# Retimed hooks in the step schedule: gate accumulation and read-back, Strassen left sums and splits, and the mLSTM numerator, normalise and transpose stages

A Trainium2 kernel in Tile, reviewed for correctness before it was run.

## The reference

~~~python
import math
import jax, jax.numpy as jnp
from jax import lax
import numpy as np
D_MODEL = 1024
BATCH = 1
SEQ = 256
DEPTH = 1
ATT_HEADS = 8
ATT_HEAD_DIM = D_MODEL // ATT_HEADS
ATT_WIDTH = ATT_HEADS * ATT_HEAD_DIM
MOBA_BLOCK = 256
MOBA_TOPK = 3
Q_CHUNK = 16
REL_BUCKETS = 32
REL_MAX_DIST = 128
ML_HEADS = 4
ML_HEAD_DIM = D_MODEL // ML_HEADS
ML_WIDTH = ML_HEADS * ML_HEAD_DIM
ML_CHUNK = 64
CONV_WIDTH = 4
EPS = 1e-6
NEG_INF = -1e30
SPLIT = [ATT_WIDTH] * 4 + [ML_WIDTH] * 5 + [ML_HEADS, ML_HEADS] + [D_MODEL, D_MODEL]
D_IN = sum(SPLIT)
SPLIT_IDX = tuple(int(i) for i in np.cumsum(SPLIT)[:-1])
kernel_name = 'moba_mlstm_gated_hybrid'
def _rmsnorm(x, w):
    xf = x.astype(jnp.float32)
    y = xf * lax.rsqrt(jnp.mean(xf * xf, axis=-1, keepdims=True) + EPS)
    return (y * w.astype(jnp.float32)).astype(x.dtype)
def _rel_bucket(dist):
    max_exact = REL_BUCKETS // 2
    n = jnp.maximum(dist, 0)
    nf = jnp.maximum(n, 1).astype(jnp.float32)
    large = max_exact + (jnp.log(nf / max_exact) / math.log(REL_MAX_DIST / max_exact)
                         * (REL_BUCKETS - max_exact)).astype(jnp.int32)
    large = jnp.minimum(large, REL_BUCKETS - 1)
    return jnp.where(n < max_exact, n, large)
def _moba_attention(q, k, v, rel_bias):
    B, H, S, d = q.shape
    nb = -(-S // MOBA_BLOCK)
    s_pad = nb * MOBA_BLOCK
    topk = min(MOBA_TOPK, nb)
    pad = ((0, 0), (0, 0), (0, s_pad - S), (0, 0))
    kp = jnp.pad(k, pad)
    vp = jnp.pad(v, pad)
    k_blocks = kp.reshape(B, H, nb, MOBA_BLOCK, d)
    v_blocks = vp.reshape(B, H, nb, MOBA_BLOCK, d)
    k_mean = jnp.mean(k_blocks.astype(jnp.float32), axis=3)
    bias_hb = rel_bias.T.astype(jnp.float32)
    scale = d ** -0.5
    bi = jnp.arange(B)[:, None, None, None]
    hi = jnp.arange(H)[None, :, None, None]
    hi5 = jnp.arange(H)[None, :, None, None, None]
    blk_ids = jnp.arange(nb)
    offs = jnp.arange(MOBA_BLOCK)
    def chunk(start):
        qc = lax.dynamic_slice_in_dim(q, start, Q_CHUNK, axis=2).astype(jnp.float32)
        qpos = start + jnp.arange(Q_CHUNK)
        qblk = start // MOBA_BLOCK
        gate = jnp.einsum('bhqd,bhnd->bhqn', qc, k_mean)
        gate = jnp.where(blk_ids < qblk, gate, NEG_INF)
        _, idx = lax.top_k(gate, topk)
        sel_ok = idx < qblk
        k_sel = k_blocks[bi, hi, idx]
        v_sel = v_blocks[bi, hi, idx]
        kpos_sel = idx[..., None] * MOBA_BLOCK + offs
        bias_sel = bias_hb[hi5, _rel_bucket(qpos[:, None, None] - kpos_sel)]
        logit_sel = jnp.einsum('bhqd,bhqkjd->bhqkj', qc, k_sel) * scale + bias_sel
        logit_sel = jnp.where(sel_ok[..., None], logit_sel, NEG_INF)
        logit_sel = logit_sel.reshape(B, H, Q_CHUNK, topk * MOBA_BLOCK)
        own_start = qblk * MOBA_BLOCK
        k_own = lax.dynamic_slice_in_dim(kp, own_start, MOBA_BLOCK, axis=2)
        v_own = lax.dynamic_slice_in_dim(vp, own_start, MOBA_BLOCK, axis=2)
        dist_own = qpos[:, None] - (own_start + offs)[None, :]
        bias_own = bias_hb[:, _rel_bucket(dist_own)]
        logit_own = jnp.einsum('bhqd,bhjd->bhqj', qc, k_own) * scale + bias_own
        logit_own = jnp.where(dist_own >= 0, logit_own, NEG_INF)
        p = jax.nn.softmax(jnp.concatenate([logit_sel, logit_own], axis=-1), axis=-1)
        p_sel = p[..., :topk * MOBA_BLOCK].reshape(B, H, Q_CHUNK, topk, MOBA_BLOCK)
        p_own = p[..., topk * MOBA_BLOCK:]
        o = (jnp.einsum('bhqkj,bhqkjd->bhqd', p_sel, v_sel)
             + jnp.einsum('bhqj,bhjd->bhqd', p_own, v_own))
        return o.astype(q.dtype)
    starts = jnp.arange(S // Q_CHUNK) * Q_CHUNK
    out = lax.map(chunk, starts)
    return jnp.moveaxis(out, 0, 2).reshape(B, H, S, d)
def _causal_dwconv(u, w, b):
    y = lax.conv_general_dilated(u, w[:, None, :].astype(u.dtype), (1,), [(CONV_WIDTH - 1, 0)],
                                 dimension_numbers=('NWC', 'WIO', 'NWC'),
                                 feature_group_count=u.shape[-1])
    return y + b.astype(u.dtype)
def _mlstm_chunkwise(q, k, v, ig, fg):
    B, NH, S, dh = q.shape
    L = ML_CHUNK
    nc = S // L
    def to_chunks(t):
        return jnp.moveaxis(t.reshape((B, NH, nc, L) + t.shape[3:]), 2, 0)
    logf = jax.nn.log_sigmoid(fg)
    causal = jnp.tril(jnp.ones((L, L), dtype=bool))
    def step(carry, xs):
        C, n, m = carry
        qc, kc, vc, igc, lfc = xs
        b = jnp.cumsum(lfc, axis=-1)
        log_d = jnp.where(causal, b[..., :, None] - b[..., None, :] + igc[..., None, :], -jnp.inf)
        m_t = jnp.maximum(b + m[..., None], jnp.max(log_d, axis=-1))
        d_mat = jnp.exp(log_d - m_t[..., None])
        inter = jnp.exp(b + m[..., None] - m_t)
        s = jnp.einsum('bhtd,bhsd->bhts', qc, kc) * d_mat
        num = (inter[..., None] * jnp.einsum('bhtd,bhde->bhte', qc, C)
               + jnp.einsum('bhts,bhse->bhte', s, vc))
        den = inter * jnp.einsum('bhtd,bhd->bht', qc, n) + jnp.sum(s, axis=-1)
        h = num / jnp.maximum(jnp.abs(den), jnp.exp(-m_t))[..., None]
        b_last = b[..., -1]
        w_log = b_last[..., None] - b + igc
        m_new = jnp.maximum(b_last + m, jnp.max(w_log, axis=-1))
        decay = jnp.exp(b_last + m - m_new)
        w_s = jnp.exp(w_log - m_new[..., None])
        C_new = decay[..., None, None] * C + jnp.einsum('bhs,bhsd,bhse->bhde', w_s, kc, vc)
        n_new = decay[..., None] * n + jnp.einsum('bhs,bhsd->bhd', w_s, kc)
        return (C_new, n_new, m_new), h
    init = (jnp.zeros((B, NH, dh, dh), jnp.float32),
            jnp.zeros((B, NH, dh), jnp.float32),
            jnp.zeros((B, NH), jnp.float32))
    _, hs = lax.scan(step, init, (to_chunks(q), to_chunks(k), to_chunks(v),
                                  to_chunks(ig), to_chunks(logf)))
    return jnp.moveaxis(hs, 0, 2).reshape(B, NH, S, dh)
def _hybrid_layer(x, c, w_ada, b_ada, norm_w, w_in, q_norm_w, k_norm_w, rel_bias, conv_w, conv_b,
                  b_igate, b_fgate, ml_norm_w, w_att_proj, w_ml_proj, w_out):
    B, S, _ = x.shape
    f32 = jnp.float32
    ada = c @ w_ada + b_ada
    shift, scale, gate = jnp.split(ada[:, None, :], 3, axis=-1)
    h = _rmsnorm(x, norm_w) * (1 + scale) + shift
    (qa, ka, va, za, qm, km, vm, zm, om, ig, fg, ga, gm) = jnp.split(h @ w_in, SPLIT_IDX, axis=-1)
    def heads(t, nh):
        return t.reshape(B, S, nh, -1).transpose(0, 2, 1, 3)
    def merge(t):
        return t.transpose(0, 2, 1, 3).reshape(B, S, -1)
    qa = _rmsnorm(heads(qa, ATT_HEADS), q_norm_w)
    ka = _rmsnorm(heads(ka, ATT_HEADS), k_norm_w)
    ya = merge(_moba_attention(qa, ka, heads(va, ATT_HEADS), rel_bias))
    ya = (ya * jax.nn.silu(za)) @ w_att_proj
    qk = jax.nn.silu(_causal_dwconv(jnp.concatenate([qm, km], axis=-1), conv_w, conv_b))
    qm, km = jnp.split(qk, 2, axis=-1)
    hm = _mlstm_chunkwise(heads(qm, ML_HEADS).astype(f32),
                          heads(km, ML_HEADS).astype(f32) * (ML_HEAD_DIM ** -0.5),
                          heads(vm, ML_HEADS).astype(f32),
                          (ig + b_igate).astype(f32).transpose(0, 2, 1),
                          (fg + b_fgate).astype(f32).transpose(0, 2, 1))
    hm = jax.nn.sigmoid(heads(om, ML_HEADS).astype(f32)) * hm
    hm = _rmsnorm(hm, ml_norm_w.reshape(ML_HEADS, 1, ML_HEAD_DIM))
    ym = (merge(hm).astype(x.dtype) * jax.nn.silu(zm)) @ w_ml_proj
    y = jax.nn.sigmoid(ga) * ya + jax.nn.sigmoid(gm) * ym
    return x + gate * (y @ w_out)
def setup_inputs(seed: int = 0) -> dict:
    key = jax.random.key(seed)
    ks = jax.random.split(key, 18)
    f32 = jnp.float32
    def nrm(k, shape, s):
        return jax.random.normal(k, shape, f32) * s
    D = D_MODEL
    return {
        'x': nrm(ks[0], (BATCH, SEQ, D), 1.0),
        'c': nrm(ks[1], (BATCH, D), 1.0),
        'w_ada': nrm(ks[2], (DEPTH, D, 3 * D), 0.5 * D ** -0.5),
        'b_ada': nrm(ks[3], (DEPTH, 3 * D), 0.02),
        'norm_w': 1.0 + nrm(ks[4], (DEPTH, D), 0.02),
        'w_in': nrm(ks[5], (DEPTH, D, D_IN), D ** -0.5),
        'q_norm_w': 1.0 + nrm(ks[6], (DEPTH, ATT_HEAD_DIM), 0.02),
        'k_norm_w': 1.0 + nrm(ks[7], (DEPTH, ATT_HEAD_DIM), 0.02),
        'rel_bias': nrm(ks[8], (REL_BUCKETS, ATT_HEADS), 0.5),
        'conv_w': nrm(ks[9], (DEPTH, CONV_WIDTH, 2 * ML_WIDTH), CONV_WIDTH ** -0.5),
        'conv_b': nrm(ks[10], (DEPTH, 2 * ML_WIDTH), 0.02),
        'b_igate': nrm(ks[11], (DEPTH, ML_HEADS), 0.1),
        'b_fgate': jnp.linspace(3.0, 6.0, ML_HEADS, dtype=f32)[None, :] + nrm(ks[12], (DEPTH, ML_HEADS), 0.1),
        'ml_norm_w': 1.0 + nrm(ks[13], (DEPTH, ML_WIDTH), 0.02),
        'w_att_proj': nrm(ks[14], (DEPTH, ATT_WIDTH, D), ATT_WIDTH ** -0.5),
        'w_ml_proj': nrm(ks[15], (DEPTH, ML_WIDTH, D), ML_WIDTH ** -0.5),
        'w_out': nrm(ks[16], (DEPTH, D, D), D ** -0.5),
    }
def reference(x, c, w_ada, b_ada, norm_w, w_in, q_norm_w, k_norm_w, rel_bias, conv_w, conv_b,
              b_igate, b_fgate, ml_norm_w, w_att_proj, w_ml_proj, w_out):
    for l in range(DEPTH):
        x = _hybrid_layer(x, c, w_ada[l], b_ada[l], norm_w[l], w_in[l], q_norm_w[l], k_norm_w[l],
                          rel_bias, conv_w[l], conv_b[l], b_igate[l], b_fgate[l], ml_norm_w[l],
                          w_att_proj[l], w_ml_proj[l], w_out[l])
    return x
_drawn_inputs = setup_inputs
def setup_inputs(seed=0):
    import zlib
    import numpy as np
    out = dict(_drawn_inputs(seed))
    spreads = {}
    factors = {'b_ada': 3.751,
     'norm_w': 8.0,
     'q_norm_w': 8.0,
     'k_norm_w': 8.0,
     'rel_bias': 2.821,
     'conv_b': 8.0,
     'b_igate': 8.0,
     'ml_norm_w': 8.0}
    for name, (base, spread) in spreads.items():
        noise = np.random.default_rng([zlib.crc32(name.encode()), seed]).standard_normal(out[name].shape)
        drawn = base * np.exp(spread * noise) if base else spread * noise
        out[name] = __import__('jax').numpy.asarray(drawn.astype(out[name].dtype))
    for name, factor in factors.items():
        out[name] = (out[name] * factor).astype(out[name].dtype)
    return out
~~~

## The kernel before

This version passed the check below.

Parts that the change does not touch are left out, as marked.

~~~python
import math
from contextlib import ExitStack
import concourse.bass as bass
import concourse.tile as tile
from concourse import mybir
from concourse._compat import with_exitstack
from concourse.masks import make_identity
F32 = mybir.dt.float32
F32R = mybir.dt.float32r
AF = mybir.ActivationFunctionType
OP = mybir.AluOpType
AX = mybir.AxisListType
D = 1024
S = 256
KT = 8
AH, AD = 8, 128
MH, MD = 4, 256
EPS = 1e-6
NEG = -1e30
BUCKETS = 32
RING, WS_AT = 1152, 80
COL = dict(qa=0, ka=1024, va=2048, za=3072, qm=4096, km=5120, vm=6144, zm=7168, om=8192,
           ig=9216, fg=9220, ga=9224, gm=10248)
D_IN = 11272
P_NW, P_SH, P_SC, P_GT, NPRM = 0, 8, 16, 24, 32
P_CB, P_CW, P_ML, P_QN, P_KN, P_G, NPRM2 = 0, 16, 80, 88, 89, 90, 91
P1_LOADS = "A0 W0 A1 W1 A2 W2 A3 W3 A4 W4 A5 W5 A6 W6 A7 W7".split()
P1_STEPS = ("R0 R1 R2 R3 K5 T0 t0 T1 T2 C0 w0 U0 H0 G0 B0 P0 x0 z0 y0 t2 B1 t1 L1 c1 a1 w1 k1 v0 Q0 q0 n0 T3 m0 "
            + "".join(f"b{k} i{k} U{k} j{k} G{k} x{k} " + ("t3 " if k == 2 else "") + f"L2 c{k + 1} z{k} y{k} a{k + 1} "
                      f"w{k + 1} k{k + 1} v{k} e{k} " for k in range(1, 7))
            + "b7 i7 U7 j7 G7 x7 z7 y7 v7 P7 Q7 q7 N7 M7").split()
WARM = 1
KX = 248
NR = 1536 + KX + 8
def rel_bucket_starts():
    first, ratio = BUCKETS // 2, math.log(128 / (BUCKETS // 2))
    out = []
    for dist in range(S):
        if dist < first:
            out.append(dist)
        else:
            out.append(min(first + int(math.log(dist / first) / ratio * (BUCKETS - first) + 1e-9),
                           BUCKETS - 1))
    return out
@with_exitstack
def tile_hybrid(ctx: ExitStack, tc: tile.TileContext, x, c, params, params2, rel_t, w_row, ada_mod, ada_gate,
                w_in, w_att_proj, w_ml_proj, w_out, out):
    nc = tc.nc
    PS = bass.MemoryType.PSUM
# ... lines 50 to 55 left out
    consts = ctx.enter_context(tc.tile_pool(name="consts", bufs=1))
    rawp = ctx.enter_context(tc.tile_pool(name="rawp", bufs=6))
    dram = ctx.enter_context(tc.tile_pool(name="dram", bufs=1, space=bass.MemoryType.DRAM))
    ctx.enter_context(tc.manual_schedule())
    ident = consts.tile([128, 128], F32, name="ident")
    ones = consts.tile([128, 128], F32, name="ones")
    prm = consts.tile([128, NPRM], F32, name="prm")
    prm2 = consts.tile([128, NPRM2], F32, name="prm2")
    relT = consts.tile([AH, BUCKETS], F32, name="relT")
    rvec = consts.tile([AH, 384], F32, name="rvec")
    hTh = consts.tile([128, KT, S], F32R, name="hTh")
    hTl = consts.tile([128, KT, S], F32R, name="hTl")
    Ab = consts.tile([128, KT], F32, name="Ab")
    Bb = consts.tile([128, KT], F32, name="Bb")
    b1 = consts.tile([128, KT], F32, name="b1")
    mhalf = consts.tile([128, 16], F32, name="mhalf")
    qns = consts.tile([128, 1], F32, name="qns")
    ssx = consts.tile([128, 2], F32, name="ssx")
    rsx = consts.tile([128, 2], F32, name="rsx")
    rvd = dram.tile([32, AH, 384], F32, name="rvd")
    bgt = prm2[:36, P_G:P_G + 1]
    p1 = ExitStack()
    ph = p1.enter_context(tc.tile_pool(name="ph1", bufs=1, reuse_waits="tile"))
    pp = p1.enter_context(tc.tile_pool(name="ps1", bufs=1, space=PS))
    xt = ph.tile([128, 2, D], F32, name="xt")
    xnT = ph.tile([128, KT, S], F32, name="xnT")
# ... lines 82 to 92 left out
    def load_ada(k):
        t = ph.tile([128, 2, D], F32, name="adat", bufs=4)
# ... lines 95 to 97 left out
    def load_row(k):
        t = rawp.tile([128, 2048], F32, name="raw")
        for c0, c1 in ((0, 512), (512, NR)) if k < 4 else ((0, NR),):
            nc.sync.dma_start(t[:, c0:c1], w_row[k, :, c0:c1])
        wrow[k] = t
# ... lines 103 to 107 left out
    def modulation_sum(k, s):
        if s:
            sums[k] = ph.tile([128, 2], F32, name="sums", bufs=2)
# ... lines 111 to 117 left out
    def modulate(k, parts="ij"):
# ... lines 119 to 123 left out
        hf[k] = ph.tile([128, S], F32, name="hf", bufs=2)
# ... lines 125 to 127 left out
    def split_hi(k, c0, c1, copy=nc.scalar.copy):
        if k not in wsp:
            wsp[k] = (ph.tile([128, NR], F32R, name="wrh", bufs=3), ph.tile([128, NR], F32R, name="wrl", bufs=3))
# ... lines 131 to 135 left out
    def mm_row(k, ch, passes=(0, 1, 2)):
        h, l = wsp[k]
        n = 512 if ch < 3 else NR - 1536
        cs = slice(ch * 512, ch * 512 + n)
        ops = ((hTh, h), (hTl, h), (hTh, l)) if ch else ((hTh, h), (hTh, l), (hTl, h))
        for i in passes:
            a, b = ops[i]
# ... lines 143 to 147 left out
    def next_loads(n):
        while n and lp[0] < len(P1_LOADS):
            (load_ada if P1_LOADS[lp[0]][0] == "A" else load_row)(int(P1_LOADS[lp[0]][1]))
            lp[0] += 1
            n -= 1
    next_loads(4)
    diag = ph.tile([128, 2, 128], F32, name="diag")
    sq = ph.tile([128, 2, D], F32, name="sq")
    cb = ph.tile([128, D], F32, name="cb")
    pp.tile([128, 512], F32, name="aux1")
    pp.tile([128, 1024], F32, name="pm1")
    pp.tile([128, 512], F32, name="pg")
    pw = pp.tile([128, 2, 512], F32, name="warm", tag="pm0")
# ... lines 161 to 164 left out
    pc = [pp.tile([128, 512], F32, name="pc0", tag="pg"), pp.tile([128, D], F32, name="pc1", tag="pm2")]
# ... lines 166 to 180 left out
    def x_transposes(kp):
        pa = pp.tile([128, 2, 256], F32, name="xps", tag=("pm1", "aux1", "pg", "aux1")[kp])
# ... lines 183 to 192 left out
    def open_banks(last):
        if last:
            pm[3] = pp.tile([128, 2, NR - 1536], F32, name="pg")
        for i in () if last else (0, 1, 2):
            pm[i] = pp.tile([128, 2, 512], F32, name=f"pm{i}", tag=f"pm{i}")
    def some(*what):
        return lambda k: [mm_row(k, ch, (i,)) for ch, i in what]
    def rel_prep(part):
        bk = rel_bucket_starts()
        for b in range(8 * part, 8 * part + 8):
            ds_ = [d for d in range(S) if bk[d] == b]
            m0, m1 = 255 - max(ds_), 255 - min(ds_) + 1
            nc.gpsimd.tensor_copy(rvec[:, m0:m1], relT[:, b:b + 1].to_broadcast([AH, m1 - m0]))
    def late_params():
# ... lines 207 to 211 left out
    for step in P1_STEPS:
# ... lines 213 to 215 left out
        else:
            dict(C=modulation, H=modulate, R=rel_prep, K=keep_clock, T=x_transposes, t=x_copy, B=open_banks,
                 w=lambda k: split_hi(k, 0, 512), x=lambda k: split_hi(k, 512, 1024), y=lambda k: split_hi(k, 1024, NR),
                 U=lambda k: split_low(k, nc.vector, 0, 512), z=lambda k: split_low(k, nc.vector, 512, 1024),
# ... lines 220 to 222 left out
                 P=lambda k: mm_row(k, 0), Q=lambda k: mm_row(k, 1, (0, 1)), q=lambda k: mm_row(k, 1, (2,)),
                 N=lambda k: mm_row(k, 2), M=lambda k: mm_row(k, 3),
# ... lines 225 to 228 left out
    STRASSEN = ('zm', 'om')
    def seg(kind, src, c0, name, stat=None):
        if name in STRASSEN:
            chunks.append(dict(kind="str", src=src, c0=c0, half=0, n=512, name=name, stat=stat))
            return
# ... lines 234 to 237 left out
    seg("ws", win, COL["za"], "za")
    seg("ws", win, COL["qm"], "qm")
    seg("ws", win, COL["km"], "km")
    seg("ws", watt, 0, "att", "ya")
    seg("tok", win, COL["zm"], "zm")
    seg("tok", win, COL["vm"], "vm")
    seg("tok", win, COL["om"], "om")
    seg("ws", win, COL["ga"], "ga")
    seg("ws", win, COL["gm"], "gm")
    seg("ws", wml, 0, "ml", "ym")
    seg("tok", wout, 0, "out", "y")
    NCH = len(chunks)
    C, step0, owner = {}, [], []
    for i, ch in enumerate(chunks):
        C[ch["name"], ch["half"]] = i
        step0.append(len(owner))
        owner.extend([i] * (14 if ch["kind"] == "str" else 4))
    NG = len(owner)
    for nm in STRASSEN:
        C[nm, 1] = C[nm, 0]
    def start(name, half=0):
        return step0[C[name, half]]
    def done(name, half):
        return step0[C[name, half]] + (14 if name in STRASSEN else 4)
    loads = []
    raw_of = {}
# ... lines 264 to 267 left out
    def raw_tile():
        return rawp.tile([128, 2048], F32, name="raw")
# ... lines 270 to 290 left out
    NSINGLE = 3
    GSEG = ("gm", "gm", "ml", "ml")
    gate_loads = []
    blocks = {}
    for i, ch in enumerate(chunks):
        if i < NSINGLE:
            for q in range(2):
# ... lines 298 to 305 left out
        elif ch["half"] == 0:
            for _ in range(GSEG.count(ch["name"])):
                gate_loads.append(add_load(mk_pair(ada_gate, 0, len(gate_loads))))
            for kp in range(4):
# ... lines 310 to 325 left out
    hl = ctx.enter_context(tc.tile_pool(name="hl", bufs=1, reuse_waits="tile"))
    ps = ctx.enter_context(tc.tile_pool(name="ps", bufs=1, space=PS, reuse_waits="tile"))
    SL = {}
    FREE = {'s2': 112, 's1': 96, 's4': 48}
    def free(tag):
        if tag in FREE:
            hl.tile([128, FREE.pop(tag)], F32, name="free_" + tag, bufs=1)
    def slot(tag, shape, dt, name):
        free(tag)
        return hl.tile(shape, dt, name=name, tag=tag, bufs=1)
    def aux(shape):
        return ps.tile(shape, F32, name="aux", bufs=4)
    whl = {}
    HB = 5
    pool_lo = set()
    for nm in ("qm", "km"):
        for hf in range(2):
            pool_lo.update((done(nm, hf) + 3, done(nm, hf) + 4))
    def split(g, between=()):
        ch = chunks[owner[g]]
        if ch["kind"] == "str":
            j = g - step0[owner[g]]
            w = form(ch["name"], j // 2)[:, 2 * (j % 2):2 * (j % 2) + 2]
        else:
            li, ks, cs = raw_of[g]
            w = rawt[li][:, ks, cs]
        n = ch["n"]
        at0 = WS_AT if ch["kind"] == "ws" else 0
        h = hl.tile([128, RING], F32R, name="wh", bufs=HB)[:, at0:at0 + 1024].rearrange("p (k n) -> p k n", k=2)[:, :, 0:n]
        l = hl.tile([128, RING], F32R, name="wl", bufs=HB)[:, at0:at0 + 1024].rearrange("p (k n) -> p k n", k=2)[:, :, 0:n]
        nc.scalar.copy(h, w)
        for fn, a in between:
            fn(*a)
        e = nc.gpsimd if g in pool_lo else nc.vector
        e.tensor_tensor(l, w, h.bitcast(F32), op=OP.subtract)
        whl[g] = (h, l)
# ... lines 362 to 366 left out
    T = {}
    def block(name, r, h):
        return rawt[blocks[name, r, h]]
    def form(name, p):
        if p in (4, 5):
            return T["t1" if p == 4 else "t4", name]
        return block(name, *((0, 0), (0, 1), (1, 0), (0, 0), None, None, (1, 1))[p])
    def sum_forms(name, which, u):
        us = slice(2 * u, 2 * u + 2)
        if which in (1, 4) and u == 0:
            T[f"t{which}", name] = slot("bias" if which == 1 else "s3", [128, 4, 512], F32, f"t{which}")
        o, a, b = {1: ("t1", (0, 0), (0, 1)), 3: ((0, 1), (0, 1), (1, 1)), 2: ((0, 0), "t1", (1, 1)),
                   4: ("t4", (0, 0), (1, 0))}[which]
        o, a, b = ((T[i, name] if isinstance(i, str) else block(name, *i))[:, us] for i in (o, a, b))
        nc.vector.tensor_tensor(o, a, b, op=OP.add)
    def left_sums():
        Sh = hl.tile([128, 48 + 4 * 512], F32R, name="Sh")[:, 48:].rearrange("p (s k m) -> p s k m", s=4, k=4)
        Sl = hl.tile([128, 4 * 512], F32R, name="Sl").rearrange("p (s k m) -> p s k m", s=4, k=4)
# ... lines 385 to 393 left out
        T["Sh"], T["Sl"], T["lsum"] = Sh, Sl, r
    def left_split(i):
        nc.scalar.copy(T["Sh"][:, i], T["lsum"][:, i])
        nc.gpsimd.tensor_tensor(T["Sl"][:, i], T["lsum"][:, i], T["Sh"][:, i].bitcast(F32), op=OP.subtract)
# ... lines 398 to 403 left out
    def str_evac(ci, p):
        ch, (ba, bb) = chunks[ci], mmt[ci]
        put = PIECE[ch["name"]]
        if p == 0:
            T["pa"] = hl.tile([128, 2, 512], F32, name="pa", tag="scr", bufs=2)
# ... lines 409 to 413 left out
        elif p == 3:
            T["pu"] = hl.tile([128, 2, 512], F32, name="pu", tag="scr", bufs=2)
# ... lines 416 to 420 left out
        elif p == 5:
            nc.vector.tensor_tensor(T["pa"][:, 0], ba[:, 1], T["pu"][:, 0], op=OP.add)
            put(T["pa"][:, 0], 1, 0)
        else:
            nc.vector.tensor_tensor(T["pu"][:, 0], bb[:, 0], T["pu"][:, 0], op=OP.subtract)
            put(T["pu"][:, 0], 0, 1)
# ... lines 427 to 430 left out
    def put_om(v, t, h):
        if "om" not in T:
            T["om"] = slot("s2", [128, 2, D], F32, "omt")
        nc.scalar.activation(T["om"][:, t, h * 512:h * 512 + 512], v, AF.Sigmoid)
    def put_vm(v, t, h):
        if "vm" not in T:
# ... lines 437 to 443 left out
    PIECE = dict(zm=put_zm, om=put_om, vm=put_vm)
    def qk_evac(ps_t, which, half, c0=0, n=512):
        if which + "t" not in T:
            T[which + "t"] = slot("s0" if which == "q" else "s1", [128, 2, 2, 512], F32, which + "t")
            T[which + "T"] = slot("s2" if which == "q" else "s3", [128, AH, S], F32, which + "T")
        nc.scalar.copy(T[which + "t"][:, half, :, c0:c0 + n], ps_t[:, :, 0:n])
    def qk_ms(which, half):
        sqt = hl.tile([128, 2, 512], F32, name="sqt", tag="scr", bufs=2)
        nc.scalar.activation(sqt, T[which + "t"][:, half], AF.Square)
        ms = hl.tile([128, 8], F32, name="ms", bufs=4)
# ... lines 454 to 460 left out
    def qk_T(which, half):
        tok, dst = T[which + "t"], T[which + "T"]
        sc = qns if which == "q" else prm2[:, P_KN:P_KN + 1]
        for h0 in (4 * half, 4 * half + 2):
            pa = aux([128, 2, 256])
# ... lines 466 to 470 left out
    def bias_read():
        L = 384
# ... lines 473 to 479 left out
    def gates_evac():
        gt = hl.tile([128, 2, 2, 32], F32, name="gt")
# ... lines 482 to 484 left out
    def gates_0():
        G = slot("s6", [36, 8, S], F32, "G")
# ... lines 487 to 492 left out
    def gates_1():
        G = T["G"]
# ... lines 495 to 501 left out
    def gates_2():
        G = T["G"]
        nc.scalar.activation(G[f, 3], G[f, 2], AF.Ln)
    def gates_3():
        G = T["G"]
# ... lines 507 to 510 left out
    def gates_copy():
        G = T["G"]
        nc.scalar.copy(G[0:4, 1], G[f, 5])
    def gates_4():
        G = T["G"]
        nc.vector.tensor_tensor_scan(G[0:4, 3], G[0:4, 1], G[0:4, 2], 0.0, op0=OP.add, op1=OP.add)
        GE = hl.tile([36, S], F32, name="GE")
        T["GE"] = GE
        nc.gpsimd.memset(GE, 0.0)
        nc.vector.tensor_tensor(GE[0:4], G[0:4, 0], G[0:4, 3], op=OP.subtract)
        nc.vector.tensor_tensor_scan(G[0:4, 4], GE[0:4], GE[0:4], 0.0, op0=OP.max, op1=OP.max)
    def gates_5():
        G = T["G"]
# ... lines 524 to 526 left out
        T["md"] = dram.tile([4, S], F32, name="md")
        nc.sync.dma_start(T["md"], G[0:4, 5])
    def gates_6():
        NM = hl.tile([128, MH, 384], F32, name="NM")
# ... lines 531 to 534 left out
    def gates_7():
        NM = T["NM"]
# ... lines 537 to 540 left out
    def gates_T():
# ... lines 542 to 544 left out
        gc = hl.tile([128, 2, 36], F32, name="gc")
        nc.vector.tensor_copy(gc, pa[:, :, 0:36])
        T["gc"] = gc
    def gates_D():
        DT = T["NM"]
# ... lines 550 to 552 left out
    def att_qk(h):
# ... lines 554 to 559 left out
        P = hl.tile([128, 384], F32, name="P", bufs=3)
        st = hl.tile([128, 4], F32, name="st", bufs=3)
# ... lines 562 to 576 left out
    def att_PT(h):
        P = T["P", h][0]
# ... lines 579 to 583 left out
    def att_av(h0):
# ... lines 585 to 595 left out
        yf = hl.tile([128, 2, 256], F32, name="yf", tag="scr", bufs=2)
# ... lines 597 to 604 left out
    def ev_za(pt, half):
        if half == 0:
            T["za"] = slot("s0", [128, AH, S], F32, "zat")
        nc.scalar.activation(T["za"][:, 4 * half:4 * half + 4], pt, AF.Silu)
    def conv(pt, half, nm, q):
        if nm not in T:
            T[nm] = slot("s3" if nm == "qm" else "s0", [128, KT, S], F32, nm + "T")
        base = (0 if nm == "qm" else 8) + 4 * half
        ii = (2 * q, 2 * q + 1)
        def col(r):
            return prm2[:, r:r + 1]
        for i in ii:
            nc.scalar.activation(T[nm][:, 4 * half + i], pt[:, i], AF.Identity, scale=col(P_CW + 48 + base + i),
                                 bias=col(P_CB + base + i))
        for j in (2, 1, 0):
            sh = 3 - j
            for i in ii:
                d = T[nm][:, 4 * half + i, sh:]
                nc.vector.scalar_tensor_tensor(d, pt[:, i, :S - sh], col(P_CW + 16 * j + base + i), d,
                                               op0=OP.mult, op1=OP.add)
    def conv_silu(half, nm, q):
        d = T[nm][:, 4 * half + 2 * q:4 * half + 2 * q + 2]
        nc.scalar.activation(d, d, AF.Silu)
    def ev_att(pt, half):
        if half == 0:
            T["att"] = slot("s4", [128, KT, S], F32, "attT")
        nc.scalar.copy(T["att"][:, 4 * half:4 * half + 4], pt)
    def ev_zm(pt, half):
        if half == 0:
            T["zm"] = slot("s1", [128, 2, D], F32, "zmt")
        nc.scalar.activation(T["zm"][:, :, half * 512:half * 512 + 512], pt, AF.Silu)
    def ev_vm(pt, half):
        if half == 0:
            T["vm"] = slot("s0", [128, 2, MH, MD + 2], F32R, "vaug")
            T["vml"] = slot("s6", [128, 2, MH, MD], F32R, "vml")
            nc.gpsimd.tensor_copy(T["vm"][:, :, :, MD:MD + 2],
                                  ones[:, 0:16].rearrange("p (t h n) -> p t h n", t=2, h=MH))
        v, hs = pt.rearrange("p t (h d) -> p t h d", d=MD), slice(2 * half, 2 * half + 2)
        nc.scalar.copy(T["vm"][:, :, hs, 0:MD], v)
        nc.vector.tensor_tensor(T["vml"][:, :, hs], v, T["vm"][:, :, hs, 0:MD].bitcast(F32), op=OP.subtract)
    def ev_om(pt, half):
        if half == 0:
            T["om"] = slot("s2", [128, 2, D], F32, "omt")
        nc.scalar.activation(T["om"][:, :, half * 512:half * 512 + 512], pt, AF.Sigmoid)
    def ev_ga(pt, half):
        if half == 0:
            T["ga"] = slot("s5", [128, KT, S], F32, "gat")
        v = T["ga"][:, 4 * half:4 * half + 4]
        nc.scalar.activation(v, pt, AF.Sigmoid)
        nc.gpsimd.tensor_tensor(v, v, T["att"][:, 4 * half:4 * half + 4], op=OP.mult)
    def ev_gm(pt, half):
        if half == 0:
            T["gm"] = slot("s1", [128, KT, S], F32, "gmt")
        nc.scalar.activation(T["gm"][:, 4 * half:4 * half + 4], pt, AF.Sigmoid)
    def ev_ml(pt, half):
        if half == 0:
            T["yh"], T["yl"] = hTh, hTl
        for q in range(2):
            ks = slice(4 * half + 2 * q, 4 * half + 2 * q + 2)
            yf = hl.tile([128, 2, 256], F32, name="yf", tag="scr", bufs=2)
            nc.vector.tensor_tensor(yf, pt[:, 2 * q:2 * q + 2], T["gm"][:, ks], op=OP.mult)
            nc.vector.tensor_tensor(yf, yf, T["ga"][:, ks], op=OP.add)
            nc.scalar.copy(T["yh"][:, ks], yf)
            nc.vector.tensor_tensor(T["yl"][:, ks], yf, T["yh"][:, ks].bitcast(F32), op=OP.subtract)
    def ml_scores(h):
        qm, km = T["qm"], T["km"]
        pa = aux([128, 384])
        for kt in range(2):
            ct = 2 * h + kt
            nc.tensor.matmul(pa[:, 0:256], km[:, ct, 0:128], qm[:, ct, :], start=kt == 0, stop=kt == 1)
        for kt in range(2):
            ct = 2 * h + kt
            nc.tensor.matmul(pa[:, 256:384], km[:, ct, 128:256], qm[:, ct, 128:256], start=kt == 0, stop=kt == 1)
        nc.vector.scalar_tensor_tensor(T["NM"][:, h], pa, MD ** -0.5, T["NM"][:, h], op0=OP.mult, op1=OP.mult)
        if "SDh" not in T:
            SD = slot("s5", [128, 2, MH, 384], F32R, "SD")
            T["SDh"], T["SDl"] = SD[:, 0], SD[:, 1]
        nc.scalar.copy(T["SDh"][:, h], T["NM"][:, h])
        nc.gpsimd.tensor_tensor(T["SDl"][:, h], T["NM"][:, h], T["SDh"][:, h].bitcast(F32), op=OP.subtract)
    def ml_num(h):
        SDh, SDl, vm, vml, so = T["SDh"], T["SDl"], T["vm"], T["vml"], T["om"]
        if "den" not in T:
            T["den"] = hl.tile([128, 2, MH], F32, name="den")
            T["ssq"] = hl.tile([128, 2, MH], F32, name="ssq")
        for t in range(2):
            pa = aux([128, MD + 2])
            for s in range(t + 1):
                cs = slice(256, 384) if s else slice(t * 128, t * 128 + 128)
                nc.tensor.matmul(pa, SDh[:, h, cs], vm[:, s, h, :], start=s == 0, stop=False)
                nc.tensor.matmul(pa[:, 0:MD], SDh[:, h, cs], vml[:, s, h, :], start=False, stop=False)
                nc.tensor.matmul(pa, SDl[:, h, cs], vm[:, s, h, :], start=False, stop=s == t)
            u = so[:, t, h * MD:(h + 1) * MD]
            nc.vector.tensor_tensor(u, pa[:, 0:MD], u, op=OP.mult)
            nc.scalar.activation(T["den"][:, t, h:h + 1], pa[:, MD:MD + 1], AF.Abs)
            sqm = hl.tile([128, MD], F32, name="sqm", bufs=2)
            nc.scalar.activation(sqm, u, AF.Square, accum_out=T["ssq"][:, t, h:h + 1])
    def ml_y(hp):
        hs = slice(2 * hp, 2 * hp + 2)
        so, sz = T["om"], T["zm"]
        em = T["gc"][:, :, 32 + 2 * hp:34 + 2 * hp]
        r = hl.tile([128, 2, 2], F32, name="r", bufs=2)
        f = hl.tile([128, 2, 2], F32, name="f", bufs=2)
        nc.vector.tensor_tensor(r, T["den"][:, :, hs], em, op=OP.max)
        nc.vector.reciprocal(r, r)
        nc.vector.tensor_tensor(f, T["ssq"][:, :, hs], r, op=OP.mult)
        nc.vector.tensor_tensor(f, f, r, op=OP.mult)
        nc.gpsimd.tensor_scalar(f, f, 1.0 / MD, EPS, op0=OP.mult, op1=OP.add)
        nc.gpsimd.tensor_tensor(f, f, mhalf[:, 0:4].rearrange("p (a b) -> p a b", a=2), op=OP.pow)
        nc.gpsimd.tensor_tensor(f, f, r, op=OP.mult)
        for t in range(2):
            for hh in range(2):
                h = 2 * hp + hh
                u = so[:, t, h * MD:(h + 1) * MD]
                nc.vector.scalar_tensor_tensor(u, u, f[:, t, hh:hh + 1], sz[:, t, h * MD:(h + 1) * MD],
                                               op0=OP.mult, op1=OP.mult)
    def ml_T(kp):
        if kp == 0:
            T["ymh"] = slot("s0", [128, KT, S], F32R, "ymh")
            T["yml"] = slot("s3", [128, KT, S], F32R, "yml")
        pa = aux([128, 2, 256])
        for kk in range(2):
            for t in range(2):
                k = 2 * kp + kk
                nc.tensor.transpose(pa[:, kk, t * 128:(t + 1) * 128], T["om"][:, t, k * 128:(k + 1) * 128], ident)
        for kk in range(2):
            k = 2 * kp + kk
            wcol = prm2[:, P_ML + k:P_ML + k + 1]
            nc.scalar.activation(T["ymh"][:, k], pa[:, kk], AF.Copy, scale=wcol)
            nc.vector.scalar_tensor_tensor(T["yml"][:, k], pa[:, kk], wcol, T["ymh"][:, k].bitcast(F32),
                                           op0=OP.mult, op1=OP.subtract)
    def gate_init():
        T["cb"] = slot("bias", [128, D], F32, "cbg")
        T["gcol"] = hl.tile([128, KT], F32, name="gcol")
        nc.scalar.dma_start(T["cb"], bass.AP(tensor=c.tensor, offset=c.offset, ap=[[0, 128], [1, D]]))
    def gate_acc(j):
        w = rawt[gate_loads[j // 2]][:, j % 2]
        nc.vector.tensor_tensor_reduce(w, w, T["cb"], 1.0, prm[:, P_GT + j:P_GT + j + 1], OP.mult, OP.add,
                                       T["gcol"][:, j:j + 1])
    def gate_write():
        T["gd"] = dram.tile([KT, 128], F32, name="gd")
        nc.sync.dma_start(T["gd"].rearrange("k p -> p k"), T["gcol"])
    def gate_read():
        gd = T["gd"]
        T["gateb"] = slot("s4", [128, D], F32, "gateb")
        nc.sync.dma_start(T["gateb"], bass.AP(tensor=gd.tensor, offset=gd.offset, ap=[[0, 128], [1, D]]))
    def load_x():
        t = raw_tile()
        T["x"] = t.rearrange("p (t d) -> p t d", t=2)
        nc.sync.dma_start(T["x"], x2)
    def ev_out(pt, c0, n, t):
        cs = slice(c0, c0 + n)
        o = hl.tile([128, n], F32, name="o", tag="scr", bufs=2)
        nc.vector.tensor_tensor(o, pt, T["gateb"][:, cs], op=OP.mult)
        nc.vector.tensor_tensor(o, o, T["x"][:, t, cs], op=OP.add)
        nc.sync.dma_start(o2[:, t, cs], o)
    EV = dict(va=ev_va, za=ev_za, att=ev_att,
              zm=ev_zm, vm=ev_vm, om=ev_om, ga=ev_ga, gm=ev_gm, ml=ev_ml)
    at(0, q_scale)
    at(0, qk_evac, pm[2], "k", 0)
    at(0, gates_evac)
    at(0, qk_evac, pm[3], "k", 1, 0, KX)
    at(1, qk_ms, "k", 0)
    at(1, qk_norm, "q", 0)
    at(2, qk_ms, "q", 1)
    at(3, qk_norm, "k", 0)
    at(3, qk_norm, "q", 1)
    at(0, bias_read)
    at(4, gates_0)
    at(6, qk_T, "q", 0)
    at(7, qk_T, "k", 0)
    at(8, qk_T, "q", 1)
    at(7, qk_norm, "k", 1)
    at(10, qk_T, "k", 1)
    for h in range(AH):
        between(10 + h, att_norm, h)
        between(9 + h, att_qk, h)
        at(11 + h, att_PT, h)
        at(9 + h, att_exp, h)
    for step, fn in ((5, gates_1), (8, gates_2), (10, gates_3), (12, gates_copy), (13, gates_4), (15, gates_5),
                     (17, gates_6), (17, gates_T), (18, gates_7), (21, gates_D)):
        at(step, fn)
    for nm in ("qm", "km"):
        for hf in range(2):
            s = done(nm, hf)
            for q in range(2):
                at(s + q, lambda i, *a: conv(mmt[i], *a), C[nm, hf], hf, nm, q)
                at(s + q + 1, conv_silu, hf, nm, q)
    for q in range(2):
        at(done("za", 0) + 1 + q, att_av, 2 * q)
        at(done("za", 1) + 1 + q, att_av, 4 + 2 * q)
    s = done("km", 0)
    at(s + 3, ml_scores, 0)
    at(s + 4, ml_scores, 1)
    s = done("km", 1)
    at(s + 3, ml_scores, 2)
    at(s + 4, ml_scores, 3)
    at(start("ga"), gate_init)
    gate_left = {}
    for q, nm in enumerate(GSEG):
        s = start(nm) - 4 + 2 * (q % 2)
        at(s, gate_acc, 2 * q)
        at(s + 1, gate_acc, 2 * q + 1)
        gate_left[s + 1] = gate_loads[q]
    at(start("ml"), gate_write)
    at(start("ml") + 2, gate_read)
    at(start("qm"), left_sums)
    for i, j in enumerate((2, 0, 3, 1)):
        at(start("qm") + 1 + i, left_split, j)
    for nm in STRASSEN:
        s = start(nm)
        for w, u, g in ((1, 0, -8), (1, 1, -7), (3, 0, -6), (3, 1, -5), (2, 0, -4), (2, 1, -3), (4, 0, -2), (4, 1, -1)):
            at(s + g, sum_forms, nm, w, u)
    for hp in range(2):
        s = done("om", hp) + (4 * hp if "om" in STRASSEN else 0)
        at(s + 1, ml_num, 2 * hp)
        at(s + 2, ml_num, 2 * hp + 1)
        at(s + 3, ml_y, hp)
        at(s + 7, ml_T, 2 * hp)
        at(s + 8, ml_T, 2 * hp + 1)
    A = HB - 1
    cons = {}
    for li, g in last_use.items():
        cons.setdefault(g, []).append(li)
    consumed = set()
    mmt = {}
    def pump():
        n = 0
        while n in consumed:
            n += 1
        issue(n + 6)
    ps.tile([128, 512], F32, name="aux", bufs=4)
    early = {1: [(qk_evac, (pm[0], "q", 0))], 3: [(qk_evac, (pm[1], "q", 1)), (qk_ms, ("q", 0))]}
    stat = dict(ya=("yah", "yal"), ym=("ymh", "yml"), y=("yh", "yl"))
    for g in range(A):
        split(g)
        for fn, a in early.get(g, []):
            fn(*a)
        consumed.update(li for li in cons.get(g, []) if li not in gate_loads)
    pump()
    for g in range(NG):
        ci = owner[g]
        kp = g - step0[ci]
        ch = chunks[ci]
        if ch["kind"] == "str" and kp and kp % 2 == 0:
            str_evac(ci, kp // 2 - 1)
        if g + A < NG:
            split(g + A, hooks_between.get(g, []))
            consumed.update(li for li in cons.get(g + A, []) if li not in gate_loads)
        if kp == 0:
            if ci > 0:
                pc = chunks[ci - 1]
                if pc["name"] == "ka":
                    qk_evac(mmt[ci - 1], "k", 1, KX, 512 - KX)
                    qk_ms("k", 1)
                elif pc["kind"] == "str":
                    str_evac(ci - 1, 6)
                elif pc["name"] in EV:
                    EV[pc["name"]](mmt[ci - 1], pc["half"])
                elif pc["name"] == "out":
                    for t in range(2):
                        ev_out(mmt[ci - 1][:, t], pc["half"] * 512, 512, t)
            sh = [128, 4, 256] if ch["kind"] == "ws" else [128, 2, 512]
            if ch["kind"] == "str":
                mmt[ci] = [ps.tile(sh, F32, name="mm", bufs=2) for _ in range(2)]
            elif ci < NCH - 1:
                mmt[ci] = ps.tile(sh, F32, name="mm", bufs=2)
        for fn, a in hooks.get(g, []):
            fn(*a)
        if g in gate_left:
            consumed.add(gate_left[g])
        pump()
        if g == NG - 8:
            load_x()
        sh_, sl_ = (hTh, hTl) if ch["stat"] is None else (T[stat[ch["stat"]][0]], T[stat[ch["stat"]][1]])
        wh, wl = whl[g]
        if ci == NCH - 1:
            continue
        if ch["kind"] == "str":
            p, ba, bb = kp // 2, *mmt[ci]
            o = (ba[:, 0], ba[:, 1], ba[:, 0], bb[:, 1], bb[:, 0], ba[:, 1], bb[:, 0])[p]
            for kk in range(2):
                k = 2 * (kp % 2) + kk
                a, b = left(p, k)
                nc.tensor.matmul(o, a, wh[:, kk], start=k == 0 and p in (0, 1, 3, 4), stop=False, skip_group_check=True)
                nc.tensor.matmul(o, a, wl[:, kk], start=False, stop=False, skip_group_check=True)
                nc.tensor.matmul(o, b, wh[:, kk], start=False, stop=k == 3, skip_group_check=True)
            continue
        for kk in range(2):
            k = 2 * kp + kk
            first, last = k == 0, k == KT - 1
            if ch["kind"] == "tok":
                for t in range(2):
                    a, b = sh_[:, k, t * 128:(t + 1) * 128], sl_[:, k, t * 128:(t + 1) * 128]
                    o = mmt[ci][:, t, 0:ch["n"]]
                    nc.tensor.matmul(o, a, wh[:, kk], start=first, stop=False)
                    nc.tensor.matmul(o, a, wl[:, kk], start=False, stop=False)
                    nc.tensor.matmul(o, b, wh[:, kk], start=False, stop=last)
            else:
                for i in range(4):
                    cs = slice(i * 128, (i + 1) * 128)
                    o = mmt[ci][:, i]
                    nc.tensor.matmul(o, wh[:, kk, cs], sh_[:, k], start=first and i % 2 == 0, stop=False,
                                     skip_group_check=True)
                    nc.tensor.matmul(o, wh[:, kk, cs], sl_[:, k], start=False, stop=False, skip_group_check=True)
                    nc.tensor.matmul(o, wl[:, kk, cs], sh_[:, k], start=False, stop=last and i % 2 == 1,
                                     skip_group_check=True)
    ci = NCH - 1
    for t, c0, n in ((0, 0, 512), (1, 0, 256), (1, 256, 256)):
        pt = ps.tile([128, n], F32, name="mm", bufs=2)
        for k in range(KT):
            wh, wl = whl[step0[ci] + k // 2]
            wh, wl = wh[:, k % 2, c0:c0 + n], wl[:, k % 2, c0:c0 + n]
            a, b = T["yh"][:, k, t * 128:(t + 1) * 128], T["yl"][:, k, t * 128:(t + 1) * 128]
            nc.tensor.matmul(pt, a, wh, start=k == 0, stop=False)
            nc.tensor.matmul(pt, a, wl, start=False, stop=False)
            nc.tensor.matmul(pt, b, wh, start=False, stop=k == KT - 1)
        ev_out(pt, 512 + c0, n, t)
_OUTS = [((1, 256, 1024), 'float32')]
def _lay_out(x, c, w_ada, b_ada, norm_w, w_in, q_norm_w, k_norm_w, rel_bias, conv_w, conv_b, b_igate, b_fgate,
             ml_norm_w, w_att_proj, w_ml_proj, w_out):
    import numpy as np
    params = np.zeros((128, NPRM), x.dtype)
    params2 = np.zeros((128, NPRM2), x.dtype)
    for p, col, a in ((params, P_NW, norm_w), (params, P_SH, b_ada), (params2, P_CB, conv_b),
                      (params2, P_ML, ml_norm_w), (params2, P_QN, q_norm_w), (params2, P_KN, k_norm_w),
                      (params2, P_CW, conv_w)):
        a = a.reshape(-1, 128).T
        p[:, col:col + a.shape[1]] = a
    params2[0:4, P_G] = b_igate[0]
    params2[32:36, P_G] = b_fgate[0]
    w_row = np.concatenate([w_in[0, :, :1536 + KX], w_in[0, :, COL["ig"]:COL["ig"] + 8]], axis=1).reshape(KT, 128, NR)
    ada_mod = w_ada[0, :, :2 * D].reshape(D, 2, KT, 128).transpose(2, 1, 3, 0)
    ada_gate = w_ada[0, :, 2 * D:].reshape(D, KT, 128).transpose(2, 1, 0)
    return dict(x=x, c=c.reshape(1, D), params=params, params2=params2, rel_t=rel_bias.T, w_row=w_row, ada_mod=ada_mod, ada_gate=ada_gate,
                w_in=w_in, w_att_proj=w_att_proj, w_ml_proj=w_ml_proj, w_out=w_out)
def kernel(**inputs):
    import numpy as _np
    import concourse.bacc as _bacc
    import concourse.tile as _tile
    from concourse import mybir as _mybir
    from concourse.bass_utils import run_bass_kernel_spmd as _run
    nc = _bacc.Bacc("TRN2", target_bir_lowering=False, num_devices=1, dynamic_dma_scratch_size=2048)
    arrays, args = {}, []
    for name, a in _lay_out(**{k: _np.asarray(v) for k, v in inputs.items()}).items():
        a = _np.ascontiguousarray(a)
        arrays[f"in_{name}_dram"] = a
        args.append(nc.dram_tensor(f"in_{name}_dram", a.shape, _mybir.dt.from_np(a.dtype), kind="ExternalInput").ap())
    for i, (shape, dtype) in enumerate(_OUTS):
        dt = _mybir.dt.from_np(_np.dtype(dtype))
        args.append(nc.dram_tensor(f"out_{i}_dram", shape, dt, kind="ExternalOutput").ap())
    with _tile.TileContext(nc) as tc:
        tile_hybrid(tc, *args)
    r = _run(nc, [arrays], core_ids=[0])
    return r.results[0]["out_0_dram"]
~~~

## The change

The change moves work between steps of the unrolled weight pipeline without changing any arithmetic. The four gate loads are reduced in eight consecutive steps during `ga` and `gm`, so the gate vector is written to DRAM and read back before `ml` starts. The Strassen left sums start two steps earlier, and their hi/lo splits are spread four steps apart to even out ScalarE and GpSimd. All mLSTM numerators are finished by the third step after `om`, so slot `s5` is free when `ev_ga` needs it, and the output transposes run in two pairs.

~~~diff
--- before.py
+++ after.py
@@ -797,26 +797,32 @@
     at(s + 4, ml_scores, 1)
     s = done("km", 1)
     at(s + 3, ml_scores, 2)
     at(s + 4, ml_scores, 3)
-    at(start("ga"), gate_init)
+    at(start("ga") - 2, gate_init)
     gate_left = {}
-    for q, nm in enumerate(GSEG):
-        s = start(nm) - 4 + 2 * (q % 2)
+    for q in range(4):
+        s = start("ga") + 4 + 2 * q
         at(s, gate_acc, 2 * q)
         at(s + 1, gate_acc, 2 * q + 1)
         gate_left[s + 1] = gate_loads[q]
-    at(start("ml"), gate_write)
-    at(start("ml") + 2, gate_read)
-    at(start("qm"), left_sums)
+    at(start("gm") + 4, gate_write)
+    at(start("gm") + 6, gate_read)
+    at(start("qm") - 2, left_sums)
     for i, j in enumerate((2, 0, 3, 1)):
-        at(start("qm") + 1 + i, left_split, j)
+        at(start("qm") + 2 + 4 * i, left_split, j)
     for nm in STRASSEN:
         s = start(nm)
         for w, u, g in ((1, 0, -8), (1, 1, -7), (3, 0, -6), (3, 1, -5), (2, 0, -4), (2, 1, -3), (4, 0, -2), (4, 1, -1)):
             at(s + g, sum_forms, nm, w, u)
     for hp in range(2):
-        s = done("om", hp) + (4 * hp if "om" in STRASSEN else 0)
+        s = done("om", hp)
+        if "om" in STRASSEN:
+            for i in range(2):
+                at(s + 1 + hp + max(hp, i), ml_num, 2 * hp + i)
+                at(s + 8 + 4 * hp, ml_T, 2 * hp + i)
+            at(s + 3 + 2 * hp, ml_y, hp)
+            continue
         at(s + 1, ml_num, 2 * hp)
         at(s + 2, ml_num, 2 * hp + 1)
         at(s + 3, ml_y, hp)
         at(s + 7, ml_T, 2 * hp)
~~~

## The check

The check is the build for the chip, then a run in the instruction-level simulator with its race detector on. The run must end, and the outputs must be finite and agree with the reference within bounds. The ways it can end:

A. it passes
B. a data race: two accesses to the same memory (SBUF, PSUM or DRAM) that nothing orders, a PSUM bank conflict among them
C. a semaphore race: a wait that different increments can meet, or an increment or clear that is not ordered with a wait and can change what the wait sees
D. deadlock or hang: instructions wait on each other for ever, whether the build finds the cycle, the simulator stops, or the run times out
E. NaN or inf turns up in an output or on the way
F. wrong values: finite, but they differ from the reference by more than the check allows
G. a read of memory that was never written or still holds another tile's data, or an access out of bounds
H. the build refuses the kernel: no space, an operand or instruction that the hardware rules do not allow, or a check of the builder such as low-precision accumulation
I. the chip stops the program with an error

## The review, before the run

Only hook steps change, so the check is whether each hook still follows its producers, and whether its slot is free without a cycle. The step numbers assume that the omitted `seg` lines give `ka` one chunk and `va` two, as `NSINGLE = 3` and the `ka` branch suggest. That gives these starts: za 12, qm 20, km 28, att 36, zm 44, vm 58, om 66, ga 80, gm 88, ml 96, out 104, with NG 112.

**Gate loads against the pump (highest risk).** `gate_acc` for q=2,3 moves from steps 92–95 to 88–91, while `GSEG` still places those two loads after gm's loads.
- Load numbers are ga 34–37, gate 38–39, gm 40–43, gate 44–45, ml 46–49, out 50–53.
- `issue(n + 6)` issues load 44 once loads 0..38 are consumed. The ga loads are consumed at 80–83 and `gate_left[85]` releases 38, so 44 is issued at step 85 and read at 88.
- Load 45 needs 39, which is released at 87, and it is read at 90. Both `rawt` entries exist in time.
- Loads 44 and 45 are marked consumed at 89 and 91, right after their last `gate_acc`. At 91, n reaches 46 and loads 50 and 51 may take their slots, with all old readers already emitted.

**Gate vector.**
- `gate_init` at 78 takes slot `bias`. Its earlier tile is t1 of om, last read when steps 74 and 75 are split, at iterations 70 and 71.
- `gate_write` at 92 follows the last `gate_acc` at 91.
- `gate_read` at 94 takes `s4`. `attT` there is last read by `ev_ga` half 1, evacuated at 88.
- The DRAM write and read keep their order and their two-step gap.

**mLSTM tail.** `done("om", hp)` is 80 for both values of hp.
- `ml_num` runs at 81, 82, 83, 83; `ml_y` at 83 and 85; `ml_T` at 88, 88, 92, 92.
- The last om piece, `str_evac(ci - 1, 6)`, is emitted at 80 before the hooks, so all of `T["om"]` exists at 81.
- At 83 `ml_y(0)` is registered before `ml_num(2)`. They touch different columns of `den` and `ssq` in any case, and `ml_y(1)` at 85 follows heads 2 and 3.
- Slot `s5`: SD is last read at 83, and `gat` is written by `ev_ga` at 84. Previously SD was still read at 85 and 86, so this is cleaner.
- Slot `s1`: zm is last read at 85, gm first written at 92. Slot `s0`: vaug is last read at 83, ymh first written at 88. Slot `s3`: t4 is last read at 73, yml first written at 88.
- `ml_T(0)`, which allocates ymh and yml, is registered before `ml_T(1)`. All four finish before the ml matmuls at 96.
- Two `ml_num` calls in one step need four `aux` tiles, and `aux` has four. They reuse the tiles of heads 0 and 1, whose readers are emitted earlier, so no cycle forms.

**Left sums (least trusted, because the slot of `r` is in omitted lines).** `lsum` used to live over steps 20–24 and now lives over 18–34.
- Its inputs should be the finished `hTh` and `hTl`, and Sh/Sl are first needed at 46.
- Next owners: `s5` gets SD at 35, `bias` gets t1 at 36, `s4` gets attT at 40, `s1` gets zm after 44, `s6` gets vml at 62, `s2` gets om after 66. All come after 34.
- Only `s3` (qmT at 24) or `s0` (kmT at 32) would close a ScalarE cycle.
- The old code makes both unlikely. At 24, `conv` was registered ahead of `left_split`, and `s0` held za until 22.
- The bias tile's attention use ends by 17, before step 18.

**Space and tags.** No shape changes. No new hl tag appears to be created in the two-step windows that the moved allocations cross, so the layout should stand.

**Numerics.** Operands and accumulation order are unchanged. Matmul start flags are untouched, and each `aux` tile has its own bank. Cross-engine waits are still generated by the framework.

Chances: A 0.90, B 0.015, C 0.005, D 0.035, E 0.005, F 0.01, G 0.015, H 0.01, I 0.005.

Forecast: A

## The result

The version passed the check. It also gave the right result on a Trainium2 chip.

## An earlier try

An earlier version of this change deadlocked:

~~~text
DeadlockException: Deadlock detected!
Tile gat_2839 (needed by I-2840, InstActivation from kernel.py::653) is waiting for a slot of tag 's5' of pool 'hl' (bufs=1); all of that tag's slots are held by SD_1891.
Tile raw_2905 (needed by I-2906, InstDMACopy from kernel.py::282) is waiting for a slot of tag 'raw' (without tag= or offset=, a tile's tag is its name) of pool 'rawp' (bufs=6); all of that tag's slots are held by raw_2634, raw_2636, raw_2698, raw_2728, raw_2758, raw_2809.
Tile aux_3018 (needed by I-3019, InstMatmult from kernel.py::693) is waiting for a slot of tag 'aux' (without tag= or offset=, a tile's tag is its name) of pool 'ps' (bufs=4); all of that tag's slots are held by aux_2844, aux_2852, aux_2965, aux_2973.
If the tiles on a line above must be live at the same time, raise bufs= for their tag or give some of them another tag.
  line 955, in kernel: with _tile.TileContext(nc) as tc:
~~~

From that version to this one:

~~~diff
--- before.py
+++ after.py
@@ -809,19 +809,25 @@
     at(start("gm") + 6, gate_read)
     at(start("qm") - 2, left_sums)
     for i, j in enumerate((2, 0, 3, 1)):
         at(start("qm") + 2 + 4 * i, left_split, j)
     for nm in STRASSEN:
         s = start(nm)
         for w, u, g in ((1, 0, -8), (1, 1, -7), (3, 0, -6), (3, 1, -5), (2, 0, -4), (2, 1, -3), (4, 0, -2), (4, 1, -1)):
             at(s + g, sum_forms, nm, w, u)
     for hp in range(2):
-        s = done("om", hp) + (2 + 4 * hp if "om" in STRASSEN else 0)
+        s = done("om", hp)
+        if "om" in STRASSEN:
+            for i in range(2):
+                at(s + 1 + hp + max(hp, i), ml_num, 2 * hp + i)
+                at(s + 8 + 4 * hp, ml_T, 2 * hp + i)
+            at(s + 3 + 2 * hp, ml_y, hp)
+            continue
         at(s + 1, ml_num, 2 * hp)
         at(s + 2, ml_num, 2 * hp + 1)
         at(s + 3, ml_y, hp)
         at(s + 7, ml_T, 2 * hp)
         at(s + 8, ml_T, 2 * hp + 1)
     A = HB - 1
     cons = {}
     for li, g in last_use.items():
         cons.setdefault(g, []).append(li)
~~~

## Which parts matter

Each of these was run through the same check:

- the change without its part at lines 801 to 804 (from `at(start("ga"), gate_init)`) of the kernel before: read memory that it had not written, or went out of bounds ("RuntimeError: Attempt to read data for sbuf tensor gcol_2696 (id: 346) accessed memory that's partially uninitialized")
- the change without its part at lines 808 to 812 (from `at(start("ml"), gate_write)`) of the kernel before: passed the check
- the change without its part at lines 818 to 818 (from `s = done("om", hp) + (4 * hp if "om" in STRASSEN else 0)`) of the kernel before: passed the check

## Why

Write S for `start("ga")`, which is 80 in the review's numbering. `done("om", hp)` equals S for both values of hp, so the counts below do not depend on omitted lines.

**Slot `s5`: SD, then `gat`.** `ev_ga` for half 0 is emitted at S+4, ahead of that step's hooks. The new lines `at(s + 1 + hp + max(hp, i), ml_num, 2 * hp + i)` put heads 0 to 3 at S+1, S+2, S+3 and S+3. Every read of SD therefore precedes the first write of `gat` in code order, and the slot wait closes no cycle.

The earlier try shows what a slip does. Its `(2 + 4 * hp ...)` put heads 0 to 3 at S+3, S+4, S+7 and S+8.
- In code order, SD is created first and I-2840 (the first `gat` write, on ScalarE) comes later. The numerators of heads 1, 2 and 3 come after I-2840. I-2840 waits for SD, whose last readers are among them.
- The aux numbers fit. After `gat_2839` come I-2840, the GpSimd multiply, the `mm` tile and one `gate_acc`, then `aux_2844`. A head's first pass takes eight numbers, giving 2844 then 2852, and 2965 then 2973. These are the four tiles of heads 1 and 2, and `aux_3018` is the first of head 3.
- I-3019 comes after all four and waits for one of them. Each is read by an `AF.Abs` activation that lies behind I-2840 on ScalarE. So ScalarE waits for head 3's matmuls, and those wait for ScalarE.

The stalled `raw` load fits as a consequence, since ScalarE copies in `split` stand behind I-2840 too.

**Reading SD after `ev_ga` is not fatal by itself.** The kernel before had heads 2 and 3 at S+5 and S+6, and it passed. The run without the part at line 818 has the same timing and also passed. Two heads need exactly four `aux` tiles, so PE can finish with SD while ScalarE is held. The earlier try left three heads, six tiles. That this count is the boundary is reasoning that fits three runs; one head more or less was not run on its own.

**`gcol`: `gate_acc`, then `gate_write`.** The accumulations now run from S+4 to S+11, and `at(start("gm") + 4, gate_write)` is S+12. Without the part at lines 801 to 804, columns 4 to 7 fall at S+12 to S+15. The hook of column 4 is registered first, so the write at S+12 would find columns 5 to 7 unwritten. That run stopped with "sbuf tensor gcol_2696 (id: 346) accessed memory that's partially uninitialized". Without the part at lines 808 to 812 the write stays at S+16, and that run passed. The early write therefore depends on the early accumulation; the converse does not hold.

**`bias` and `s4`.** `gate_init` at S-2 follows the last split that reads om's t1, at S-9. `gate_read` at S+14 follows the last `ev_ga` read of `attT`, at S+8.

**Normalise and transposes.** `ml_y` at S+3 and S+5 follows its heads. `ml_T` at S+8 takes `s0` after `vaug` was last read at S+3. `ev_gm` takes `s1` at S+12, after `zm` was last read at S+5.

**Not settled.** The slot of `r` in `left_sums` is in omitted lines, so the margin of the last `left_split` is unknown. Old and new timing both passed. How early the two gate loads of `ml` are issued rests on omitted load code; the passing run shows only that they are in time. No run shows whether the change is faster.

## On a chip

The version also gave the right result on a Trainium2 chip, so what a simulator pass leaves open was tried there, though nothing shown says over how many runs. One place that leans on real ordering is `gate_write` followed by `gate_read` through DRAM: the Trainium skill, "DMA: Bandwidth & Descriptors", says that a shared queue does not order such a pair and that a wait on the completion semaphore does. In this code that wait is left to the framework.

## The review in hindsight

The forecast of A was right. The step closest to a known failure was "Slot `s5`: SD is last read at 83, and `gat` is written by `ev_ga` at 84", because that is where the earlier try deadlocked. The step "`gate_write` at 92 follows the last `gate_acc` at 91" was a decisive count: the run with the old accumulation steps failed on exactly that pair.

One omission did no harm. "Previously SD was still read at 85 and 86, so this is cleaner" passes over why the old order worked at all. After `ev_ga` the old kernel had two heads left, which take two `aux` tiles each, and `bufs=4` just covers them. Counting that would have shown how little room the kernel before had, and that one more head behind `ev_ga` would need more `aux` tiles than there are; the earlier try, with three heads there, deadlocked.

The least trust went to the left sums, whose slot lies in omitted lines. That remains open except for the passing runs.

## What to carry to other kernels

When hooks are retimed, list for each single-buffered slot the last read of the old tile and the first write of the new one in code order. Where the write comes first, count the small-pool tiles, such as the four `aux` buffers here, that the remaining readers need before the blocked engine can release any: the runs above passed with four and deadlocked with six. Also check producer and consumer steps as a pair, since moving `gate_write` without moving `gate_acc` read columns that were not yet written.
